# A change to a kernel

A Trainium2 kernel in Tile for eight cores. Each change is traced through the code before it is run; then its result is given, and at the end why.

## The inputs

From the reference program:

~~~python
D_MODEL = 1024
BATCH = 1
SEQ = 256
DEPTH = 4
N_MIXERS = 3
MOBA_HEADS = 8
MOBA_HEAD_DIM = D_MODEL // MOBA_HEADS
MOBA_BLOCK = 256
MOBA_TOPK = 3
MOBA_Q_BLOCK = 64
SCONV_WIDTH = 3
GDN_HEADS = 8
GDN_HEAD_DIM = D_MODEL // GDN_HEADS
GDN_CONV_WIDTH = 4
GDN_CHUNK = 64
FFN_DIM = 2816
FFN_CONV_WIDTH = 3
NORM_EPS = 1e-6
NEG_INF = -1e30
N_MOBA = (DEPTH + 2) // 3
N_SCONV = (DEPTH + 1) // 3
N_GDN = DEPTH // 3
kernel_name = 'hybrid_moba_shortconv_gdn_convffn'
_drawn_inputs = setup_float32
def setup_float32(seed: int = 0) -> dict:
    key = jax.random.key(0)
    ks = jax.random.split(key, 24)
    f32 = jnp.float32
    d = D_MODEL
    def dense(k, shape):
        return jax.random.normal(k, shape, f32) * (shape[-2] ** -0.5)
    def gain(k, shape):
        return 1.0 + 0.02 * jax.random.normal(k, shape, f32)
    def conv(k, shape):
        return jax.random.normal(k, shape, f32) * (shape[-2] ** -0.5)
    dt = jnp.exp(jax.random.uniform(ks[14], (N_GDN, GDN_HEADS), f32, math.log(1e-3), math.log(1e-1)))
    return {
        'x': jax.random.normal(ks[0], (BATCH, SEQ, d), f32),
        'mix_norm': gain(ks[1], (DEPTH, d)),
        'ffn_norm': gain(ks[2], (DEPTH, d)),
        'final_norm': gain(ks[3], (d,)),
        'moba_w_qkv': dense(ks[4], (N_MOBA, d, 3 * d)),
        'moba_w_o': dense(ks[5], (N_MOBA, d, d)),
        'sconv_w_in': dense(ks[6], (N_SCONV, d, 3 * d)),
        'sconv_conv': conv(ks[7], (N_SCONV, SCONV_WIDTH, d)),
        'sconv_w_out': dense(ks[8], (N_SCONV, d, d)),
        'gdn_w_in': dense(ks[9], (N_GDN, d, 4 * d + 2 * GDN_HEADS)),
        'gdn_conv': conv(ks[10], (N_GDN, GDN_CONV_WIDTH, 3 * d)),
        'gdn_a_log': jnp.log(jax.random.uniform(ks[11], (N_GDN, GDN_HEADS), f32, 1.0, 16.0)),
        'gdn_dt_bias': dt + jnp.log(-jnp.expm1(-dt)),
        'gdn_norm': gain(ks[12], (N_GDN, GDN_HEAD_DIM)),
        'gdn_w_o': dense(ks[13], (N_GDN, d, d)),
        'ffn_w_up': dense(ks[15], (DEPTH, d, 2 * FFN_DIM)),
        'ffn_conv': conv(ks[16], (DEPTH, FFN_CONV_WIDTH, 2 * FFN_DIM)),
        'ffn_w_down': dense(ks[17], (DEPTH, FFN_DIM, d)),
    }
def setup_float32(seed=0):
    import zlib
    import numpy as np
    out = dict(_drawn_inputs(seed))
    spreads = {}
    factors = {}
    for name, (base, spread) in spreads.items():
        noise = np.random.default_rng([zlib.crc32(name.encode()), seed]).standard_normal(out[name].shape)
        drawn = base * np.exp(spread * noise) if base else spread * noise
        out[name] = jnp.asarray(drawn.astype(out[name].dtype))
    for name, factor in factors.items():
        out[name] = (out[name] * factor).astype(out[name].dtype)
    return out
def setup_inputs():
    return {k: jnp.asarray(v).astype(jnp.bfloat16) for k, v in setup_float32(0).items()}
~~~

## The kernel

This version passes the check below. Parts that the changes do not touch are left out, as marked.

~~~python
import bisect
import ml_dtypes
import numpy as np
import concourse.bass as bass
from concourse import mybir
BF = mybir.dt.bfloat16
F32 = mybir.dt.float32
F16 = mybir.dt.float16
ALU = mybir.AluOpType
AF = mybir.ActivationFunctionType
AX = mybir.AxisListType
D = 1024
SEQ = 256
NP = 2
PT = SEQ // NP
OT = PT // 8
FF = 2816
FS = FF // 8
OFF = (0, 128, 224)
EPS = 1e-6
NEG = -1e30
GROUPS = [list(range(8))]
LC = tuple(float(c) for c in np.polynomial.chebyshev.Chebyshev.interpolate(
    lambda t: np.log1p(t) / np.maximum(t, 1e-12), 4, domain=[0, 1]).convert(kind=np.polynomial.Polynomial).coef)
LEAD = (17.45, 16.59, -1.96, 2.98, -0.14, 0.8, 6.82, 3.15, 2.89, 0.76, 0.37, 6.11, 1.89, 0.88, 21.39, 19.96, -4.78, 1.23, -22.29, -26.42, 7.63, 6.4)
GUARD = 0.05
COLD = 5.2
LATE = 0.0
FLEX = {"S": 0.0, "V": 0.05, "G": 0.4}
MASKE = (0, 0, 0)
PSB = (4, 3)
CORES = ("core_a", "core_b", "hbm")
def input_shard_spec():
    return {
        "moba_w_o": (None, CORES, None),
        "sconv_w_out": (None, CORES, None),
        "gdn_w_o": (None, CORES, None),
        "ffn_w_down": (None, CORES, None),
    }
def _core_tables():
    t = np.zeros((8, 128, 392), np.float32)
    i = np.arange(128)[:, None]
    for r in range(8):
        for p, (a, n) in enumerate(((0, 128), (128, 256))):
            d = p * 128 + i - np.arange(n)[None, :]
            t[r, :, a:a + n] = np.where(d >= 0, -(2.0 ** -(r + 1)) * d, NEG)
        t[r, :, 384 + r] = 1.0
    return t.reshape(8 * 128, 392).astype(ml_dtypes.bfloat16)
def _tables():
    a = np.arange(128)[:, None]
    b = np.arange(128)[None, :]
    t = []
    for m in ((a // 4 == b // 4), (a // 4 != b // 4) & (a // 16 == b // 16), (a // 16 != b // 16)):
        t += [m * (b > a) * -1.0, m * (a > b) * -1.0]
    t.append((a <= b) * 1.0)
    return np.stack(t, axis=1).astype(ml_dtypes.bfloat16)
class LZ:
    def __init__(self, k, root, shape, fn, key=None):
        self.k, self.root, self.shape, self.fn, self.key = k, root, tuple(shape), fn, key
    def get(self):
        return self.fn()
    def __getitem__(self, i):
        return LZ(self.k, self.root, np.broadcast_to(np.int8(0), self.shape)[i].shape, lambda: self.fn()[i], self.key)
    def on(self, key):
        return LZ(self.k, self.root, self.shape, self.fn, key)
    def unsqueeze(self, i):
        sh = list(self.shape)
        sh.insert(i, 1)
        return LZ(self.k, self.root, sh, lambda: self.fn().unsqueeze(i), self.key)
    def to_broadcast(self, sh):
        return LZ(self.k, self.root, sh, lambda: self.fn().to_broadcast(sh), self.key)
    def rearrange(self, pat, **kw):
        lhs, rhs = pat.split("->")
        def parse(t):
            out, cur = [], None
            for w in t.replace("(", " ( ").replace(")", " ) ").split():
                if w == "(":
                    cur = []
                elif w == ")":
                    out.append(cur)
                    cur = None
                elif cur is None:
                    out.append([w])
                else:
                    cur.append(w)
            return out
        size = dict(kw)
        for grp, n in zip(parse(lhs), self.shape):
            free = [w for w in grp if w not in size]
            known = 1
            for w in grp:
                known *= size.get(w, 1)
            for w in free:
                size[w] = n // known
        sh = []
        for grp in parse(rhs):
            n = 1
            for w in grp:
                n *= size[w]
            sh.append(n)
        return LZ(self.k, self.root, sh, lambda: self.fn().rearrange(pat, **kw), self.key)
class Root:
    def __init__(self, kind, tag, nbufs, dt):
        self.kind, self.tag, self.nbufs, self.dt = kind, tag, nbufs, dt
        self.ops, self.last_w, self.readers = [], {}, {}
        self.last_any = None
        self.prev = None
class Op:
    def __init__(self, eng, dur, lat, fn, name):
        self.eng, self.dur, self.lat, self.fn, self.name = eng, dur, lat, fn, name
        self.preds, self.succs = {}, []
        self.new = []
        self.boost = self.late = 0.0
        self.xfer = 0.0
        self.roots = []
        self.accum = self.f32 = False
        self.flex = ""
class Eng:
    def __init__(self, k, name, real):
        self._k, self._n, self._r = k, name, real
    def __getattr__(self, f):
        def call(*a, **kw):
            return self._k.rec(self._n, self._r, f, a, kw)
        return call
class K:
    def __init__(self, tc, ins, outs):
        self.tc, self.nc, self.ins, self.out = tc, tc.nc, ins, outs[0]
        nc = self.nc
        self.n = self.st = 0
        self.ops, self.loads = [], []
        self.T, self.V, self.S, self.G = (Eng(self, n, e) for n, e in
                                          (("T", nc.tensor), ("V", nc.vector), ("S", nc.scalar), ("G", nc.gpsimd)))
        self.tagseq = {}
    def mk(self, kind, pool, shape, dt, name, tag, bufs):
# ... lines 135 to 138 left out
        def get():
            if not cell:
                cell.append(getattr(self, pool).tile(list(shape), dt, name=nm, tag=tag, bufs=bufs))
            return cell[0]
# ... lines 143 to 147 left out
    def ps(self, p=None):
        p = self.p if p is None else p
        return self.mk("ps", "psum", [128, 512], F32, "ps", f"ps{p}", PSB[p])
    def psb(self, p=None):
        p = self.p if p is None else p
        return self.mk("ps", "psum", [128, 1024], BF, "psb", f"ps{p}", PSB[p])
    def w(self, shape, dt, tag, bufs=1):
        return self.mk("sb", "work", shape, dt, tag, f"{tag}_{self.p}", bufs)
    def c(self, shape, dt, name, tag=None):
        return self.mk("sb", "const", shape, dt, name, tag or name, 1)
    def copy(self, out, in_, scale=None, engs="SV"):
        get = lambda v: v.get() if isinstance(v, LZ) else v
        kw = dict(out=out, in_=in_) if scale is None else dict(out=out, in_=in_, scale=scale)
        nc = self.nc
        def fn():
            o, i = out.get(), in_.get()
            if op.eng == "S":
                return nc.scalar.activation(out=o, in_=i, func=AF.Copy, **({} if scale is None else {"scale": get(scale)}))
            e = nc.vector if op.eng == "V" else nc.gpsimd
            if scale is None:
                return e.tensor_copy(out=o, in_=i)
            return e.tensor_scalar(out=o, in0=i, scalar1=get(scale), scalar2=None, op0=ALU.mult)
        op = Op(engs[0], 0, 0.14, fn, "copy")
        op.flex = engs
        reads = [in_] + ([scale] if isinstance(scale, LZ) else [])
        op.durs = {e: self.cost(e, ("tensor_copy" if scale is None else "tensor_scalar") if e != "S" else "activation", out, reads, kw)[0] for e in engs}
        op.dur = op.durs[engs[0]]
        op.p, op.st = self.p, self.st
        self.link(op, reads, [out])
        self.ops.append(op)
        return op
    def link(self, op, reads, writes):
# ... lines 180 to 184 left out
        def same(a, b):
            return a.eng == b.eng and not a.flex and not b.flex
        def dep(o, lat):
            if op.f32 and o.eng in "VSG" and lat:
                lat = 0.28
            if o is not op:
                op.preds[o] = max(op.preds.get(o, 0.0), lat)
        for z in reads:
            r = z.root
# ... lines 194 to 227 left out
    def cost(self, eng, f, out, reads, kw):
        def size(z):
            n = 1
            for v in z.shape[1:]:
                n *= v
            return n
        n = size(out)
        if eng == "T":
# ... lines 236 to 240 left out
            return max(0.024, n * 0.00049 + 0.003), 0.196
        ptr = sum(1 for a in ("scalar1", "scalar2", "scalar", "scale", "bias") if isinstance(kw.get(a), LZ))
        psum = any(z.root.kind == "ps" for z in reads)
        n = max([n] + [size(z) for z in reads if f == "tensor_reduce"])
# ... lines 245 to 280 left out
        def fn():
            cc = self.cc
            o, s = out.get(), send.get()
            inc = cc.remote_dma_broadcast_einops(o, s, remote_sem=cc.sems[i], **pattern)
            cc.wait_inc(cc.sems[i], inc, acquire=[o])
# ... lines 286 to 291 left out
    def load(self, out, in_, us, eng="sync", more=()):
        op = Op("SP", 0.05, 0.95, None, "load")
        op.xfer = us
        op.q = eng
        op.fn = lambda: getattr(self.nc, eng).dma_start(out=out.get(), in_=in_)
        self.link(op, [], [out] + list(more))
        self.loads.append(op)
        return op
    def schedule(self, rounds=4):
# ... lines 301 to 304 left out
        for o in allops:
            for q in o.preds:
                q.succs.append(o)
        for o in ops:
# ... lines 309 to 311 left out
        while stack:
            o = stack.pop()
            order.append(o)
            for q in o.preds:
                st[q] -= 1
                if st[q] == 0:
                    stack.append(q)
        for o in order:
            o.tail = o.dur + (o.xfer + 0.4 if o.name == "xchg" else 0) + max([s.tail + s.preds[o] for s in o.succs], default=0.0)
        top = {}
        for o in ops:
# ... lines 323 to 335 left out
    def simulate(self):
        def ready(o):
            t = 0.0
            for q, lat in o.preds.items():
                t = max(t, q.fin + lat + (1.5 if q.name == "load" and q.start > 14.0 else 0.0))
            return t
        free = dict.fromkeys("TVSG", 0.0)
# ... lines 343 to 345 left out
        for o in self.ops:
            npred[o] = sum(1 for q in o.preds if q.name != "load")
            if npred[o] == 0:
                for e in o.flex or o.eng:
# ... lines 350 to 361 left out
        def slot(o):
            t = 0.0
            for r in o.new:
                if r in alloc:
                    continue
                if tag_alloc[r.tag] < r.idx and o.name != "load":
                    if not all(x.ops[0].name == "load" for x in self.tagseq[r.tag][tag_alloc[r.tag]:r.idx]):
                        return None
                if r.idx >= r.nbufs:
                    fr = free_at[r.tag]
                    if len(fr) < r.idx - r.nbufs + 1:
                        return None
                    t = max(t, fr[r.idx - r.nbufs])
            return t
# ... lines 376 to 430 left out
    def place(self):
# ... lines 432 to 434 left out
        for o in self.loads:
            rel = 0.0
            t = max(t, issue + 0.46 if o.q == "sync" else t)
            for r in o.roots:
                if r.idx >= r.nbufs:
                    old = self.tagseq[r.tag][r.idx - r.nbufs]
                    rel = max(rel, self.freed[old] + 0.3)
            for q, lat in o.preds.items():
                if q.name != "load":
                    rel = max(rel, q.fin + lat)
# ... lines 445 to 459 left out
    def warm(self):
        W, COLS, N = 0.853, 1250, 128
        pe = sorted((o for o in self.ops if o.eng == "T"), key=lambda o: o.start)
        out = []
        def fn():
            return self.nc.tensor.matmul(self.scr.get()[:, 0:N], lhsT=self.warmrhs.get()[:, 0:128], rhs=self.warmrhs.get()[:], start=True, stop=True)
        end = pe[-1].start
# ... lines 467 to 487 left out
    def emit(self):
# ... lines 489 to 492 left out
        for i, o in enumerate(self.loads):
# ... lines 494 to 501 left out
            o.anchor = a
            t = max(prev, want, max([q.fin for q in o.preds if q.name != "load"], default=0.0),
                    max([self.freed[r.prev] for r in o.roots if r.prev is not None and r.idx >= r.nbufs], default=0.0))
            if a is None and want < 3.0:
# ... lines 506 to 516 left out
        for t, _, _, o in evs:
            b = o.fn()
            if o.name == "load":
                if o.anchor is not None and hasattr(o.anchor, "b"):
                    self.tc.add_manual_dep(b.ins, o.anchor.b.ins.name, mybir.DependencyInfo(
# ... lines 522 to 524 left out
    def setup(self):
        nc, ins, G = self.nc, self.ins, self.G
# ... lines 527 to 529 left out
        G.affine_select(out=self.ident[:], in_=self.ident[:], compare_op=ALU.not_equal, fill=1.0,
                        base=0, pattern=[[-1, 128]], channel_multiplier=1)
# ... lines 532 to 540 left out
        G.memset(self.epsr[:], (128.0 * EPS) ** 0.5)
        self.identf = self.c([128, 128], F32, "identf")
        G.tensor_copy(out=self.identf[:], in_=self.ident[:])
        self.onesf = self.c([128, 128], F32, "onesf")
        G.memset(self.onesf[:], 1.0)
        self.onec = self.c([128, 3], BF, "onec")
        G.memset(self.onec.on(2)[:, 2:3], 128.0)
        G.memset(self.onec.on(0)[:, 0:1], 1.0 / 1024.0)
        G.memset(self.onec.on(1)[:, 1:2], 1.0)
        pid = self.pid
        x = ins["x"]
# ... lines 552 to 566 left out
        for p in range(NP):
            self.load(self.xown_r.on(p)[p * OT:(p + 1) * OT, :],
                      x[0].rearrange("(p r t) d -> p (r t) d", p=NP, r=8)[p, bass.ds(pid * OT, OT), :], 0.1)
        pid = self.pid
        self.grow2 = self.c([84, 128], BF, "grow2")
# ... lines 572 to 587 left out
    def load_qkv(self, j):
        self.wqkv[j] = self.c([128, 8, 3, 128], BF, "wqkv")
        src = self.ins["moba_w_qkv"][j].rearrange("(k p) (g n) -> p k g n", p=128, g=3)
        for g in (0, 2, 1):
            if j == 0 and g == 1:
                self.load(self.xrow[1][:], self.ins["x"][0, PT:2 * PT, :], 0.76)
            for h in range(4 if j else 2):
                n = 2 if j else 4
                self.load(self.wqkv[j].on((g, h * n // 2))[:, n * h:n * h + n, g, :], src[:, n * h:n * h + n, g, bass.ds(self.pid * 128, 128)], 0.73 * n / 4,
                          more=() if j else (self.wqkv[j].on((g, 2 * h + 1)),))
    def load_wo(self, key, name, j):
        self.wo[key] = t = self.c([128, D], BF, f"wo_{name}")
        for h in range(2):
            self.load(t.on(h)[:, 512 * h:512 * h + 512], self.ins[name][j][:, 512 * h:512 * h + 512], 0.4)
# ... lines 602 to 615 left out
    def load_sc(self):
        self.wsc = self.c([128, 8, 3, 128], BF, "wsc")
        src = self.ins["sconv_w_in"][0].rearrange("(k p) (g n) -> p k g n", p=128, g=3)
        for g in (1, 2, 0):
            for h in range(2):
                self.load(self.wsc.on((g, 2 * h))[:, 4 * h:4 * h + 4, g, :], src[:, 4 * h:4 * h + 4, g, bass.ds(self.pid * 128, 128)], 0.73,
                          more=(self.wsc.on((g, 2 * h + 1)),))
        self.load_wo("sconv", "sconv_w_out", 0)
    def load_gdn_small(self):
        nc, pid, ins = self.nc, self.pid, self.ins
        gw = ins["gdn_w_in"][0].rearrange("(k p) n -> p k n", p=128)
        self.wba = self.c([128, 8, 16], BF, "wba")
        self.load(self.wba[:], gw[:, :, 4096:4112], 0.45)
        tabs = nc.inline_tensor(_tables(), name="gdn_tab")
        self.tab = self.c([128, 7, 128], BF, "tab")
        self.load(self.tab[:], tabs[:, :, :], 0.9)
        self.gab = self.c([128, 2], BF, "gab")
        self.load(self.gab.on(0)[:, 0:1], ins["gdn_a_log"][0:1, bass.ds(pid, 1)].to_broadcast([128, 1]), 0.06)
        self.load(self.gab.on(1)[:, 1:2], ins["gdn_dt_bias"][0:1, bass.ds(pid, 1)].to_broadcast([128, 1]), 0.06)
    def load_gdn(self):
        pid, ins = self.pid, self.ins
        self.wgd = self.c([128, 8, 4, 128], BF, "wgd")
        gw = ins["gdn_w_in"][0].rearrange("(k p) n -> p k n", p=128)
        for g in range(4):
            for h in range(4):
                self.load(self.wgd.on((g, h))[:, 2 * h:2 * h + 2, g, :], gw[:, 2 * h:2 * h + 2, bass.ds(pid * 128 + g * 1024, 128)], 0.365)
        self.load_wo("gdn", "gdn_w_o", 0)
    def prep(self):
        T, V, G = self.T, self.V, self.G
        self.gT = self.c([128, 76], F32, "gT")
        pt = self.psb(0)
        T.transpose(pt[:, 0:32], self.growm[:], self.ident[0:32, 0:32])
        V.tensor_copy(out=self.gT.on(0)[:, 0:32], in_=pt[:, 0:32])
    def prep2(self):
        T, V, G = self.T, self.V, self.G
        pt = self.psb(0)
        T.transpose(pt[:, 0:44], self.grow[:], self.ident[0:44, 0:44])
        self.copy(self.gT.on(1)[:, 32:76], pt[:, 0:44])
        self.xs = [self.c([128, 8, OT], F32, f"xs{p}") for p in range(NP)]
        pt = self.psb(0)
        for c in range(8):
            T.transpose(pt[:, c * 32:(c + 1) * 32], self.xown_r[:, c * 128:(c + 1) * 128], self.ident[0:32, 0:32])
        ptv = pt[:, 0:256].rearrange("p (c q t) -> p c q t", c=8, q=NP)
        for p in range(NP):
            self.copy(self.xs[p][:], ptv[:, :, p, :])
    def prep3(self):
        T, V, G = self.T, self.V, self.G
        self.cT = self.c([128, 84], F32, "cT")
        pt = self.psb(0)
        T.transpose(pt[:, 0:84], self.grow2[0:84, :], self.ident[0:84, 0:84])
        self.copy(self.cT[:], pt[:, 0:84])
        self.cTh = self.c([128, 84], F32, "cTh")
        V.tensor_scalar(out=self.cTh[:], in0=self.cT[:], scalar1=0.5, scalar2=None, op0=ALU.mult)
        self.ub = [self.c([128, 6, 2 + SEQ], BF, f"ub{i}") for i in range(2)]
        for u in self.ub:
            G.memset(u.on("z")[:, :, 0:2], 0.0)
        self.cx = self.c([128, 2 + SEQ], BF, "cx")
        G.memset(self.cx.on("z")[:, 0:2], 0.0)
        self.gbuf = self.c([128, 3, 3 + SEQ], BF, "gbuf")
        G.memset(self.gbuf.on("z")[:, :, 0:3], 0.0)
        self.S1 = self.c([128, 128], BF, "S1")
        self.sel16 = self.c([OT, OT, 4], F32, "sel16")
        G.tensor_copy(out=self.sel16[:], in_=self.identf[0:OT, 0:OT].unsqueeze(2).to_broadcast([OT, OT, 4]))
    def diag(self, out, col, src):
        return self.copy(out, self.ident[:], src[:, col:col + 1], "VS")
    def diag_ffn(self, l):
        self.dff[l] = self.c([128, 3, 6, 128], BF, f"dff{l % 3}")
        for g in range(2):
            for j in range(3):
                for k in range(3):
                    q = l * 6 + k * 2 + g
                    self.diag(self.dff[l].on((k, g, j))[:, k, g * 3 + j, :], 24 * j + q, self.cTh if g == 0 else self.cT).late = 3.0 if l == 3 else 0.0
    def diag_sc(self):
        self.dsc = self.c([128, 3, 128], BF, "dsc")
        for k in range(3):
            self.diag(self.dsc.on(k)[:, k, :], 72 + k, self.gT.on(1))
    def diag_gd(self):
        self.dgd = self.c([128, 4, 3, 128], BF, "dgd")
        for s in range(3):
            for k in range(4):
                self.diag(self.dgd.on((k, s))[:, k, s, :], 72 + k * 3 + s, self.cTh)
    def slot(self, p):
        i = self.nx[p] % 4
        self.nx[p] += 1
        b = self.xb[p]
        def half(f):
            return LZ(self, self.ring(("x", p, i, f)), [128, 8, 64], lambda: b.get()[:, i, f])
        return [half(0), half(1)]
    def rslot(self, p):
        i = self.nr[p] % 4
        self.nr[p] += 1
        b = self.rb[p]
        return LZ(self, self.ring(("r", p, i)), [128, 8, OT], lambda: b.get()[:, i])
    def ring(self, key):
        return self.rings.setdefault(key, Root("sb", key, 99, BF))
    def gather(self, send, r, us):
        self.xchg(r, send, dict(repeat="R p f -> S p R f"), us)
        return r
    def gbc(self, gi, n, f=None):
        g = self.gT.on(0 if gi < 4 else 1)
        a, m = (gi * 8, 8) if f is None else (gi * 8 + 4 * f, 4)
        return g[:, a:a + m].unsqueeze(2).to_broadcast([128, m, n])
    def rsq(self, out, in_, n=1):
        np_ = out.shape[0]
        self.V.tensor_scalar(out=out, in0=in_, scalar1=EPS, scalar2=None, op0=ALU.add)
        self.G.tensor_tensor(out=out, in0=out, in1=self.mhalf[0:np_, 0:n], op=ALU.pow)
    def mm2(self, out, a, b):
        return self.T.matmul(out, lhsT=a, rhs=b, start=True, stop=True)
    def first_norm(self, p):
        T, V, S = self.T, self.V, self.S
        xr = self.xrow[p]
        h = self.slot(p)
        for b in range(2):
            pt = self.psb()
            for c in range(4):
                T.transpose(pt[:, c * 128:(c + 1) * 128], xr[:, (4 * b + c) * 128:(4 * b + c + 1) * 128], self.ident[:])
            hv = h[b].rearrange("p r (c t) -> p c r t", c=4)
            if b == 0:
                V.tensor_tensor(out=hv, in0=pt[:, 0:512].rearrange("p (c r t) -> p c r t", c=4, r=8),
                                in1=self.gT.on(0)[:, 0:4].unsqueeze(2).unsqueeze(3).to_broadcast([128, 4, 8, OT]), op=ALU.mult)
            else:
                for c in range(4):
                    S.activation(out=hv.on(c)[:, c], in_=pt[:, c * 128:(c + 1) * 128].rearrange("p (r t) -> p r t", r=8),
                                 func=AF.Copy, scale=self.gT.on(0)[:, 4 + c:5 + c])
        junk = self.w([128, D], BF, "junk")
        rs = self.w([128, 1], F32, "rs0")
        S.activation(out=junk[:], in_=xr[:], func=AF.Square, scale=1.0 / 32.0, accum_out=rs[:])
        self.rsq(rs[:], rs[:])
        dg = self.w([128, 128], F32, "gz")
        V.tensor_scalar(out=dg[:], in0=self.identf[:], scalar1=rs[:, 0:1], scalar2=None, op0=ALU.mult)
        pb = self.ps()
        self.mm2(pb[:, 0:128], self.onesf[:], dg[:])
        rb = self.rslot(p)
        self.copy(rb, pb[:, 0:128].rearrange("p (r t) -> p r t", r=8))
        return h, rb
    def reduce(self, p, rs, gi, last=False):
        T, V, S = self.T, self.V, self.S
        xs = self.xs[p]
        sq = self.w([128, 8, OT], BF, "sq")
        h = None if last else self.slot(p)
        for f in range(2):
            pr = self.ps()
            for r in range(8):
                T.matmul(pr[:, 0:64], lhsT=self.ident[:], rhs=rs[f][:, r, :], start=(r == 0), stop=(r == 7))
            xf = xs.on(f)[:, 4 * f:4 * f + 4, :]
            V.tensor_tensor(out=xf.rearrange("p c t -> p (c t)"), in0=pr[:, 0:64], in1=xf.rearrange("p c t -> p (c t)"), op=ALU.add)
            if not last:
                xg = self.w([128, 4, OT], BF, f"xg{f}")
                V.tensor_tensor(out=xg[:], in0=xf, in1=self.gbc(gi, OT, f), op=ALU.mult)
                self.gather(xg[:].rearrange("p c t -> p (c t)"), h[f], 0.38)
        if last:
            xg = self.w([128, 2, OT, 4], F32, "xgl")
            for f in range(2):
                V.tensor_tensor(out=xg.on(f)[:, f].rearrange("p t c -> p c t"), in0=xs[:].rearrange("p (c f) t -> p f c t", f=2)[:, f],
                                in1=self.gT.on(1)[:, gi * 8:gi * 8 + 8].rearrange("p (c f) -> p f c", f=2)[:, f].unsqueeze(2).to_broadcast([128, 4, OT]),
                                op=ALU.mult)
        S.activation(out=sq[:], in_=xs[:], func=AF.Square)
        pst = self.ps()
        for c in range(8):
            T.matmul(pst[0:OT, 0:1], lhsT=sq[:, c, :], rhs=self.onec.on(0)[:, 0:1], start=(c == 0), stop=(c == 7)).late = 0.0 if c else LATE
        rst = self.w([OT, 1], F32, "rst")
        self.rsq(rst[:], pst[0:OT, 0:1])
        pb = self.ps()
        if last:
            self.mm2(pb[0:64, 0:1], self.sel16[:].rearrange("p t c -> p (t c)"), rst[:])
            rcol = self.w([64, 1], F32, "rcol")
            self.copy(rcol[:], pb[0:64, 0:1])
            return xg, rcol
        dg = self.w([OT, OT], F32, "dg16")
        V.tensor_scalar(out=dg[:], in0=self.identf[0:OT, 0:OT], scalar1=rst[:, 0:1], scalar2=None, op0=ALU.mult)
        self.mm2(pb[:, 0:OT], self.onesf[0:OT, :], dg[:]).late = LATE
        sr = self.w([128, OT], F32, "srs")
        self.copy(sr[:], pb[:, 0:OT])
        rb = self.gather(sr[:], self.rslot(p), 0.19)
        return h, rb
    def scale(self, out, in_, rb, n):
        self.V.tensor_tensor(out=out, in0=in_.rearrange("p (n t) -> p n t", n=n),
                             in1=rb.rearrange("p r t -> p (r t)").unsqueeze(1).to_broadcast([128, n, PT]), op=ALU.mult)
    def hc(self, h, c):
        return h[c // 4][:, :, (c % 4) * OT:(c % 4 + 1) * OT]
    def proj_w(self, h, wfun, ntile, out):
        for i in range(ntile):
            for k in range(8):
                self.T.matmul(out(i).rearrange("p (a b) -> p a b", a=8), lhsT=wfun(k, i), rhs=self.hc(h, k),
                              start=(k == 0), stop=(k == 7))
    def out_proj(self, p, lhs, rhs_list):
        rs = self.slot(p)
        for f in range(2):
            send = self.w([128, 8, 64], BF, f"ysend{f}")
            for b in range(2):
                py = self.ps()
                for c2 in range(2):
                    c = f * 4 + b * 2 + c2
                    for j, rhs in enumerate(rhs_list):
                        self.T.matmul(py[:, c2 * 128:(c2 + 1) * 128], lhsT=lhs(j, c), rhs=rhs,
                                      start=(j == 0), stop=(j == len(rhs_list) - 1))
                o = send.on(b).rearrange("p s (c t) -> p c s t", c=4)[:, b * 2:(b + 1) * 2]
                i = py[:, 0:256].rearrange("p (c s t) -> p c s t", c=2, s=8)
                self.copy(o, i)
            self.xchg(rs[f], send[:], dict(rearrange="R p S f -> S p R f"), 0.38)
        return rs
    def ffn(self, l, p, hr):
        h, rb = hr
        V, S, T = self.V, self.S, self.T
        wup, wdn, ub = self.wup[l], self.wdn[l], self.ub[l % 2]
        t0 = 2 + p * PT
        prev = "z" if p == 0 else p - 1
        pc = []
        for g in range(2):
            pg = self.ps()
            self.proj_w(h, lambda k, i: wup.on((g, k // 2))[:, k, g, OFF[i]:OFF[i] + 128], 3, lambda i: pg[:, i * 128:(i + 1) * 128])
            self.scale(ub.on((p, g))[:, 3 * g:3 * g + 3, t0:t0 + PT], pg[:, 0:384], rb, 3)
        for g in range(2):
            o = self.ps()
            pc.append(o)
            for j in range(3):
                for k in range(3):
                    src = ub.on((p, g))[:, g * 3 + j, t0 - 2 + k:t0 - 2 + k + PT]
                    T.matmul(o[:, j * 128:(j + 1) * 128], lhsT=self.dff[l].on((k, g, j))[:, k, g * 3 + j, :],
                             rhs=src, start=(k == 0), stop=(k == 2))
            if p > 0:
                self.extra(o, ub.on((p - 1, g)))
        cg, cu = pc
        th = self.w([128, 384], F32, "th")
        S.activation(out=th[:], in_=cg[:, 0:384], func=AF.Tanh)
        sg = self.w([128, 384], F32, "sg")
        V.scalar_tensor_tensor(out=sg[:], in0=th[:], scalar=1.0, in1=cg[:, 0:384], op0=ALU.add, op1=ALU.mult)
        act = self.w([128, 3, 128], BF, "act")
        V.tensor_tensor(out=act[:].rearrange("p j t -> p (j t)"), in0=sg[:], in1=cu[:, 0:384], op=ALU.mult)
        return self.out_proj(p, lambda j, c: wdn.on((j, c // 4))[:, j, c * 128:(c + 1) * 128], [act[:, j, :] for j in range(3)])
    def extra(self, out, read):
        for o in out.root.ops:
            if o.eng == "T":
                for q in read.root.last_w.get(read.key), :
                    if q is not None and q is not o:
                        o.preds[q] = max(o.preds.get(q, 0.0), q.lat)
                read.root.readers.setdefault(read.key, []).append(o)
    def moba(self, j, p, hr):
        h, rb = hr
        V, S, T = self.V, self.S, self.T
# ... lines 856 to 872 left out
        ls = self.w([128, 1], F32, "ls")
        S.activation(out=pe[:, 0:n], in_=s[:, 0:n], func=AF.Exp, bias=nm[:, 0:1], accum_out=ls[:])
        rl = self.w([128, 1], F32, "rl")
        V.reciprocal(out=rl[:], in_=ls[:])
# ... lines 877 to 879 left out
        T.transpose(pv[:, 0:128], vT, self.ident[:])
        self.copy(v.on(p)[:, p, :], pv[:, 0:128])
        pt = self.psb()
        for b in range(p + 1):
# ... lines 884 to 887 left out
        pT = self.w([128, SEQ], BF, "pT")
        self.copy(pT[:, 0:n], pt[:, 0:n])
        po = self.ps()
        for b in range(p + 1):
            T.matmul(po[:, 0:128], lhsT=v.on(b)[:, b, :], rhs=pT[:, b * 128:(b + 1) * 128], start=(b == 0), stop=(b == p))
        o = self.w([128, 128], BF, "o")
        self.copy(o[:], po[:, 0:128])
        wo = self.wo[f"moba{j}"]
        return self.out_proj(p, lambda _, c: wo.on(c // 4)[:, c * 128:(c + 1) * 128], [o[:]])
    def sconv(self, p, hr):
        h, rb = hr
        V, T = self.V, self.T
# ... lines 900 to 905 left out
        V.tensor_tensor(out=self.cx.on(p)[:, t0:t0 + PT], in0=cxb[:, 0, :], in1=cxb[:, 1, :], op=ALU.mult)
        pc = self.ps()
        for k in range(3):
            T.matmul(pc[:, 0:128], lhsT=self.dsc.on(k)[:, k, :], rhs=self.cx.on(p)[:, t0 - 2 + k:t0 - 2 + k + PT], start=(k == 0), stop=(k == 2))
        if p > 0:
            self.extra(pc, self.cx.on(p - 1))
        y = self.w([128, 128], BF, "o")
        V.tensor_tensor(out=y[:], in0=cxb[:, 2, :], in1=pc[:, 0:128], op=ALU.mult)
        wo = self.wo["sconv"]
        return self.out_proj(p, lambda _, c: wo.on(c // 4)[:, c * 128:(c + 1) * 128], [y[:]])
    def gdn_prep(self):
        G = self.G
        selm = self.c([128, 16, 8], F32, "selm")
        G.tensor_tensor(out=selm[:], in0=self.wba[:].rearrange("p k (g r) -> p (k g) r", g=2),
                        in1=self.ctab[:, 384:392].unsqueeze(1).to_broadcast([128, 16, 8]), op=ALU.mult).late = 8.0
        sel = self.c([128, 16], F32, "wbsel")
        self.V.tensor_reduce(out=sel[:], in_=selm[:], axis=AX.X, op=ALU.add)
        self.wbx = self.c([128, 8, 128], BF, "wbx")
        self.V.memset(self.wbx[:], 0.0)
        self.V.tensor_copy(out=self.wbx[:, :, 0:2], in_=sel[:].rearrange("p (k g) -> p k g", g=2))
        self.ident16 = self.c([128, 128], F16, "ident16")
        G.tensor_copy(out=self.ident16[:], in_=self.ident[:])
        self.idid = self.c([128, 2, 128], F16, "idid")
        G.tensor_copy(out=self.idid[:], in_=self.ident[:].unsqueeze(1).to_broadcast([128, 2, 128]))
        self.epsq = self.c([128, 2], F32, "epsq")
        G.memset(self.epsq.on(0)[:, 0:1], 128.0 * EPS)
        G.memset(self.epsq.on(1)[:, 1:2], EPS)
        self.nega = self.c([128, 1], F32, "nega")
        self.S.activation(out=self.nega[:], in_=self.gab.on(0)[:, 0:1], func=AF.Exp).late = 8.0
        G.tensor_scalar(out=self.nega[:], in0=self.nega[:], scalar1=-1.0, scalar2=None, op0=ALU.mult)
        self.dtb = self.c([128, 1], F32, "dtb")
        G.tensor_copy(out=self.dtb[:], in_=self.gab.on(1)[:, 1:2]).late = 8.0
    def gates(self, p, h, rb):
        V, S, T, G = self.V, self.S, self.T, self.G
        pg = self.ps()
        for k in range(8):
            T.matmul(pg[:, 0:128].rearrange("p (a b) -> p a b", a=8), lhsT=self.wbx[:, k, :],
                     rhs=self.hc(h, k), start=(k == 0), stop=(k == 7))
        gl = self.w([2, 128], F32, "gl")
        V.tensor_tensor(out=gl[:], in0=pg[0:2, 0:128], in1=rb[0:2].rearrange("p r t -> p (r t)"), op=ALU.mult)
        pl = self.ps()
        self.mm2(pl[:, 0:2], gl[:], self.identf[0:2, 0:2])
        tn = self.w([128, 1], F32, "tn")
        S.activation(out=tn[:], in_=pl[:, 0:1], func=AF.Tanh, scale=0.5)
        u = self.w([128, 1], F32, "u")
        S.activation(out=u[:], in_=pl[:, 1:2], func=AF.Abs, bias=self.dtb[:, 0:1])
        S.activation(out=u[:], in_=u[:], func=AF.Exp, scale=-1.0)
        zz = self.w([128, 1], F32, "zz")
        V.tensor_scalar(out=zz[:], in0=pl[:, 1:2], scalar1=self.dtb[:, 0:1], scalar2=0.0, op0=ALU.add, op1=ALU.max)
        beta = self.w([128, 1], F32, "beta")
        V.tensor_scalar(out=beta[:], in0=tn[:], scalar1=0.5, scalar2=0.5, op0=ALU.mult, op1=ALU.add)
        y = self.w([128, 1], F32, "ylog")
        V.tensor_scalar(out=y[:], in0=u[:], scalar1=LC[4], scalar2=LC[3], op0=ALU.mult, op1=ALU.add)
        V.tensor_tensor(out=y[:], in0=y[:], in1=u[:], op=ALU.mult)
        for c in (2, 1, 0):
            V.scalar_tensor_tensor(out=y[:], in0=y[:], scalar=LC[c], in1=u[:], op0=ALU.add, op1=ALU.mult)
        e = self.w([128, 1], F32, "elog")
        S.activation(out=e[:], in_=y[:], func=AF.Exp, scale=-1.0)
        V.scalar_tensor_tensor(out=e[:], in0=u[:], scalar=1.0, in1=e[:], op0=ALU.add, op1=ALU.mult)
        V.scalar_tensor_tensor(out=y[:], in0=e[:], scalar=-1.0, in1=y[:], op0=ALU.add, op1=ALU.add)
        V.tensor_scalar(out=zz[:], in0=y[:], scalar1=zz[:, 0:1], scalar2=self.nega[:, 0:1], op0=ALU.add, op1=ALU.mult)
        return beta, zz
    def decays(self, p, zz):
        V, S, T, G = self.V, self.S, self.T, self.G
        tg = self.w([128, 128], F32, "tg")
        V.tensor_scalar(out=tg[:], in0=self.tab[:, 6, :], scalar1=zz[:, 0:1], scalar2=None, op0=ALU.mult)
        pc = self.ps()
        self.mm2(pc[:, 128:129], tg[:], self.onesf[:, 0:1])
        self.mm2(pc[:, 0:128], self.onesf[:], tg[:])
        ncg = self.w([128, 1], F32, "ncg")
        V.tensor_scalar(out=ncg[:], in0=pc[:, 128:129], scalar1=-1.0, scalar2=None, op0=ALU.mult)
        dec = self.w([128, 2, 128], F32, "dec")
        V.tensor_scalar(out=dec.on(0)[:, 0, :], in0=pc[:, 0:128], scalar1=ncg[:, 0:1], scalar2=0.0, op0=ALU.add, op1=ALU.min)
        S.activation(out=dec.on(1)[:, 1, :], in_=pc[:, 0:128], func=AF.Relu, bias=ncg[:, 0:1])
        S.activation(out=dec.on(0)[:, 0, :], in_=dec.on(0)[:, 0, :], func=AF.Exp)
        S.activation(out=dec.on(1)[:, 1, :], in_=dec.on(1)[:, 1, :], func=AF.Exp, scale=-1.0)
        er = None
        if p > 0:
            er = self.w([128, 128], F32, "er")
            S.activation(out=er[:], in_=pc[:, 0:128], func=AF.Exp)
        md = []
        for m, e in enumerate(MASKE):
            o = self.w([128, 2, 128], BF if e == 2 else F32, f"md{m}")
            (V if e else G).tensor_tensor(out=o[:], in0=dec[:], in1=self.tab[:, 2 * m:2 * m + 2, :], op=ALU.mult)
            md.append(o)
        return ncg, dec, er, md
    def inverse(self, p, pk, md):
        V, S, T, G = self.V, self.S, self.T, self.G
        idt = self.ident16
        def cp(e, out, in_):
            self.copy(out, in_)
        def masked(m, tag):
            o = self.w([128, 2, 128], F16, tag)
            V.tensor_tensor(out=o[:].rearrange("p a b -> p (a b)"), in0=pk[:, 0:256], in1=md[m][:].rearrange("p a b -> p (a b)"), op=ALU.mult)
            return o
        def pair(e, tag, terms, add=None):
            ps = self.ps()
            for i in range(2):
                o = ps[:, i * 128:(i + 1) * 128]
                if add is not None:
                    T.matmul(o, lhsT=idt[:], rhs=add[:, i, :], start=True, stop=False)
                T.matmul(o, lhsT=terms[i][0], rhs=terms[i][1], start=add is None, stop=True)
            out = self.w([128, 2, 128], F16, tag)
            cp(e, out[:].rearrange("p a b -> p (a b)"), ps[:, 0:256])
            return out
        def one(e, tag, a, b, dt=F16, add=None):
            ps = self.ps()
            if add is not None:
                T.matmul(ps[:, 0:128], lhsT=idt[:], rhs=add, start=True, stop=False)
            T.matmul(ps[:, 0:128], lhsT=a, rhs=b, start=add is None, stop=True)
            out = self.w([128, 128], dt, tag)
            cp(e, out[:], ps[:, 0:128])
            return out
        Q = masked(0, "Q")
        O1 = masked(1, "O1")
        O2 = masked(2, "O2")
        E = one(S, "E", Q[:, 1, :], Q[:, 0, :])
        ps = self.ps()
        T.matmul(ps[:, 0:256], lhsT=idt[:], rhs=self.idid[:].rearrange("p a b -> p (a b)"), start=True, stop=False)
        T.matmul(ps[:, 0:256], lhsT=idt[:], rhs=Q[:].rearrange("p a b -> p (a b)"), start=False, stop=False)
        for i, (a, b) in enumerate((((idt, E), (Q[:, 1, :], E)), ((E, idt), (E, Q[:, 1, :])))):
            for n, (x, y) in enumerate((a, b)):
                T.matmul(ps[:, i * 128:(i + 1) * 128], lhsT=x[:], rhs=y[:], start=False, stop=(i == 1 and n == 1))
        P = self.w([128, 2, 128], F16, "P")
        cp(S, P[:].rearrange("p a b -> p (a b)"), ps[:, 0:256])
        R = pair(S, "R", [(O1[:, 1, :], P[:, 0, :]), (P[:, 0, :], O1[:, 1, :])])
        E = one(S, "E", R[:, 1, :], R[:, 0, :])
        M = pair(V, "M", [(P[:, 1, :], R[:, 0, :]), (R[:, 0, :], P[:, 1, :])], P)
        P = pair(S, "P", [(M[:, 1, :], E[:]), (E[:], M[:, 1, :])], M)
        R = pair(S, "R", [(O2[:, 1, :], P[:, 0, :]), (P[:, 0, :], O2[:, 1, :])])
        R2 = pair(S, "R2", [(R[:, 1, :], R[:, 0, :]), (R[:, 0, :], R[:, 1, :])])
        M = pair(V, "M", [(P[:, 1, :], R[:, 0, :]), (R[:, 0, :], P[:, 1, :])], P)
        E = one(S, "E", R2[:, 1, :], R2[:, 0, :])
        M2 = pair(V, "M2", [(M[:, 1, :], R2[:, 0, :]), (R2[:, 0, :], M[:, 1, :])], M)
        return one(S, "TT", M2[:, 1, :], E[:], BF, M2[:, 0, :])
    def gdn(self, p, hr):
        h, rb = hr
        V, S, T, G = self.V, self.S, self.T, self.G
        pp = self.ps()
        self.proj_w(h, lambda k, i: self.wgd.on((i, k // 2))[:, k, i, :], 3, lambda i: pp[:, i * 128:(i + 1) * 128])
# ... lines 1046 to 1048 left out
        beta, zz = self.gates(p, h, rb)
        pc = self.ps()
        for i in range(3):
            for k in range(4):
                T.matmul(pc[:, i * 128:(i + 1) * 128], lhsT=self.dgd.on((k, i))[:, k, i, :], rhs=gb.on(p)[:, i, t0 - 3 + k:t0 - 3 + k + PT],
                         start=(k == 0), stop=(k == 3))
        if p > 0:
            self.extra(pc, gb.on(p - 1))
        ncg, dec, er, md = self.decays(p, zz)
        pz = self.ps()
        self.proj_w(h, lambda k, i: self.wgd.on((3, k // 2))[:, k, 3, :], 1, lambda i: pz[:, 0:128])
        z = self.w([128, 128], F32, "zg")
        self.scale(z[:].unsqueeze(1), pz[:, 0:128], rb, 1)
        th = self.w([128, 384], F32, "th")
        S.activation(out=th[:], in_=pc[:, 0:384], func=AF.Tanh)
        qs = self.w([128, 384], BF, "sgb")
        V.scalar_tensor_tensor(out=qs[:], in0=th[:], scalar=1.0, in1=pc[:, 0:384], op0=ALU.add, op1=ALU.mult)
        sq = self.w([128, 256], BF, "gsq")
        S.activation(out=sq[:], in_=qs[:, 0:256], func=AF.Square)
        pn = self.ps()
        self.mm2(pn[:, 0:1], sq[:, 0:128], self.onec.on(2)[:, 2:3])
        self.mm2(pn[:, 1:2], sq[:, 128:256], self.onec.on(1)[:, 1:2])
        rn = self.w([128, 2], F32, "rn")
        V.tensor_tensor(out=rn[:], in0=pn[:, 0:2], in1=self.epsq[:], op=ALU.add)
        G.tensor_tensor(out=rn[:], in0=rn[:], in1=self.mhalf[:], op=ALU.pow)
# ... lines 1074 to 1077 left out
        kt, kbt, qt = (qkt.on(i)[:, i, :] for i in range(3))
        self.copy(kt, ptr[:, 128:256], rn[:, 1:2])
        V.tensor_scalar(out=kbt, in0=ptr[:, 128:256], scalar1=rn[:, 1:2], scalar2=beta[:, 0:1], op0=ALU.mult, op1=ALU.mult)
        self.copy(qt, ptr[:, 0:128], rn[:, 0:1])
        vbt = self.w([128, 128], BF, "vbt")
        self.copy(vbt[:], ptr[:, 256:384], beta[:, 0:1])
        pqk = self.psb()
        for i, a in enumerate((kt, kbt, qt)):
            T.transpose(pqk[:, i * 128:(i + 1) * 128], a, self.ident[:])
        qk = self.w([128, 3, 128], BF, "qk")
        self.copy(qk[:].rearrange("p a b -> p (a b)"), pqk[:, 0:384])
        kn, kb, qn = (qk[:, i, :] for i in range(3))
        pk = self.ps()
        self.mm2(pk[:, 0:128], kn, kb)
        self.mm2(pk[:, 128:256], kb, kn)
        self.mm2(pk[:, 256:384], kn, qn)
        TT = self.inverse(p, pk, md)
        at = self.w([128, 128], BF, "attT")
        V.tensor_tensor(out=at[:], in0=pk[:, 256:384], in1=dec.on(0)[:, 0, :], op=ALU.mult)
        G.affine_select(out=at[:], in_=at[:], compare_op=ALU.is_ge, fill=0.0, base=0, pattern=[[1, 128]], channel_multiplier=-1)
        gz = self.w([128, 128], F32, "gz")
        S.activation(out=gz[:], in_=z[:], func=AF.Tanh, scale=0.5)
        V.scalar_tensor_tensor(out=gz[:], in0=gz[:], scalar=1.0, in1=z[:], op0=ALU.add, op1=ALU.mult)
        G.tensor_scalar(out=gz[:], in0=gz[:], scalar1=self.gT.on(1)[:, 75:76], scalar2=0.5, op0=ALU.mult, op1=ALU.mult)
        vn = self.w([128, 128], BF, "vn")
        if p == 0:
            kd = self.w([128, 128], BF, "kd")
            G.tensor_scalar(out=kd[:], in0=kt, scalar1=dec.on(0)[:, 0, 127:128], scalar2=None, op0=ALU.mult)
            pu = self.ps()
            self.mm2(pu[:, 0:128], TT[:], vbt[:])
            self.copy(vn[:], pu[:, 0:128])
            pS = self.ps()
            self.mm2(pS[:, 0:128], kd[:], vn[:])
            self.copy(self.S1[:], pS[:, 0:128])
            po = self.ps()
            self.mm2(po[:, 0:128], at[:], vn[:])
            self.mm2(po[:, 128:129], self.onesf[0:1, :], self.epsr[0:1, 0:1])
        else:
            eg = self.w([128, 1], F32, "eg")
            S.activation(out=eg[:], in_=ncg[:], func=AF.Exp, scale=-1.0)
            kbg = self.w([128, 128], BF, "kd")
            G.tensor_scalar(out=kbg[:], in0=kbt, scalar1=eg[:, 0:1], scalar2=-1.0, op0=ALU.mult, op1=ALU.mult)
            qd = self.w([128, 128], BF, "qd")
            G.tensor_tensor(out=qd[:], in0=qn, in1=er[:], op=ALU.mult)
            pw = self.ps()
            self.mm2(pw[:, 0:128], kbg[:], TT[:])
            wT = self.w([128, 128], BF, "wT")
            self.copy(wT[:], pw[:, 0:128])
            pu = self.ps()
            T.matmul(pu[:, 0:128], lhsT=TT[:], rhs=vbt[:], start=True, stop=False)
            T.matmul(pu[:, 0:128], lhsT=wT[:], rhs=self.S1[:], start=False, stop=True)
            self.copy(vn[:], pu[:, 0:128])
            po = self.ps()
            e = self.mm2(po[:, 128:129], self.onesf[0:1, :], self.epsr[0:1, 0:1])
            T.matmul(po[:, 0:128], lhsT=qd[:], rhs=self.S1[:], start=True, stop=False)
            T.matmul(po[:, 0:128], lhsT=at[:], rhs=vn[:], start=False, stop=True)
        ssj = self.w([128, 129], F32, "ssj")
        so = self.w([128, 1], F32, "so")
        S.activation(out=ssj[:], in_=po[:, 0:129], func=AF.Square, scale=128.0 ** -0.5, accum_out=so[:])
        G.tensor_tensor(out=so[:], in0=so[:], in1=self.mhalf[:, 0:1], op=ALU.pow)
        og = self.w([128, 128], BF, "og")
        self.copy(og[:], po[:, 0:128], so[:, 0:1])
        pt = self.psb()
        T.transpose(pt[:, 0:128], og[:], self.ident[:])
# ... lines 1142 to 1144 left out
        return self.out_proj(p, lambda _, c: wo.on(c // 4)[:, c * 128:(c + 1) * 128], [oT[:]])
    def finish(self, p, xg, rcol):
        pt = self.ps()
        for f in range(2):
            self.mm2(pt[0:64, f * 128:(f + 1) * 128], xg[:, f].rearrange("p t c -> p (t c)"), self.identf[:])
        s = self.w([64, 256], BF, "hsend")
        self.copy(s[:], pt[0:64, 0:256], rcol[:, 0:1])
        b = self.fin[p]
        return self.gather(s[:], LZ(self, self.ring(("f", p)), [64, 8, 256], lambda: b.get()[:]), 0.73)
    def store(self, p, r):
        nc = self.nc
        dst = self.out[0].rearrange("(p r t) (c d) -> p (t c) r d", p=NP, r=8, d=256)[p]
        nc.sync.dma_start(out=dst, in_=r.get())
    def build(self):
# ... lines 1159 to 1168 left out
        def each(f):
            out = []
            for p in range(NP):
                self.p = p
                out.append(f(p))
            return out
        for l in range(4):
# ... lines 1176 to 1189 left out
            self.st = 3 + 2 * l
            hr = each(lambda p: self.reduce(p, rs[p], l + 1 if l < 3 else 8, last=(l == 3)))
        return each(lambda p: self.finish(p, *hr[p]))
    def run(self):
        tc, nc = self.tc, self.nc
        with tc.sbuf_pool(name="const", bufs=1) as self.const, \
                tc.sbuf_pool(name="work", bufs=1) as self.work, \
                tc.psum_pool(name="psum", bufs=1) as self.psum:
            NX = (8 * 5 - 2) * NP
            self.xb = [self.c([128, 4, 2, 8, 64], BF, f"xb{p}") for p in range(NP)]
            self.fin = [self.c([64, 8, 256], BF, f"fin{p}") for p in range(NP)]
            self.rb = [self.c([128, 4, 8, OT], F32, f"rb{p}") for p in range(NP)]
            self.rings = {}
            self.nx, self.nr, self.xi = [0, 0], [0, 0], 0
# ... lines 1204 to 1211 left out
def kernel(tc, ins, outs):
    K(tc, ins, outs).run()
~~~

## The check

Each version is built for the chip and then run in the instruction-level simulator with its race detector on. The run must end, and the outputs must be finite and agree with the reference within bounds. A version can fail by a data race, a semaphore race, a deadlock, NaN or inf, wrong values, a read of memory that it has not written, or a refusal by the build. The simulator fills memory that was never written with NaN and refuses most reads of bytes that still belong to an earlier tile. Tile gives a tile its slot at its first write; tiles of one tag take their slots in the order in which the code first writes them, while other ready work may be reordered; a deadlock over slots is found when the kernel is built.

## Change 1, to the kernel above

~~~diff
--- before.py
+++ after.py
@@ -674,8 +674,6 @@
         self.gbuf = self.c([128, 3, 3 + SEQ], BF, "gbuf")
         G.memset(self.gbuf.on("z")[:, :, 0:3], 0.0)
         self.S1 = self.c([128, 128], BF, "S1")
-        self.sel16 = self.c([OT, OT, 4], F32, "sel16")
-        G.tensor_copy(out=self.sel16[:], in_=self.identf[0:OT, 0:OT].unsqueeze(2).to_broadcast([OT, OT, 4]))
     def diag(self, out, col, src):
         return self.copy(out, self.ident[:], src[:, col:col + 1], "VS")
     def diag_ffn(self, l):
@@ -771,16 +769,18 @@
                                 op=ALU.mult)
         S.activation(out=sq[:], in_=xs[:], func=AF.Square)
         pst = self.ps()
+        if last:
+            for c in range(8):
+                T.matmul(pst[0:4 * OT, 0:1], lhsT=sq[:, c, :].unsqueeze(2).to_broadcast([128, OT, 4]), rhs=self.onec.on(0)[:, 0:1],
+                         start=(c == 0), stop=(c == 7))
+            rcol = self.w([4 * OT, 1], F32, "rcol")
+            self.rsq(rcol[:], pst[0:4 * OT, 0:1])
+            return xg, rcol
         for c in range(8):
             T.matmul(pst[0:OT, 0:1], lhsT=sq[:, c, :], rhs=self.onec.on(0)[:, 0:1], start=(c == 0), stop=(c == 7)).late = 0.0 if c else LATE
         rst = self.w([OT, 1], F32, "rst")
         self.rsq(rst[:], pst[0:OT, 0:1])
         pb = self.ps()
-        if last:
-            self.mm2(pb[0:64, 0:1], self.sel16[:].rearrange("p t c -> p (t c)"), rst[:])
-            rcol = self.w([64, 1], F32, "rcol")
-            self.copy(rcol[:], pb[0:64, 0:1])
-            return xg, rcol
         dg = self.w([OT, OT], F32, "dg16")
         V.tensor_scalar(out=dg[:], in0=self.identf[0:OT, 0:OT], scalar1=rst[:, 0:1], scalar2=None, op0=ALU.mult)
         self.mm2(pb[:, 0:OT], self.onesf[0:OT, :], dg[:]).late = LATE
@@ -976,13 +976,13 @@
         V.tensor_scalar(out=ncg[:], in0=pc[:, 128:129], scalar1=-1.0, scalar2=None, op0=ALU.mult)
         dec = self.w([128, 2, 128], F32, "dec")
         V.tensor_scalar(out=dec.on(0)[:, 0, :], in0=pc[:, 0:128], scalar1=ncg[:, 0:1], scalar2=0.0, op0=ALU.add, op1=ALU.min)
-        S.activation(out=dec.on(1)[:, 1, :], in_=pc[:, 0:128], func=AF.Relu, bias=ncg[:, 0:1])
+        relu = S.activation(out=dec.on(1)[:, 1, :], in_=pc[:, 0:128], func=AF.Relu, bias=ncg[:, 0:1])
         S.activation(out=dec.on(0)[:, 0, :], in_=dec.on(0)[:, 0, :], func=AF.Exp)
         S.activation(out=dec.on(1)[:, 1, :], in_=dec.on(1)[:, 1, :], func=AF.Exp, scale=-1.0)
         er = None
         if p > 0:
             er = self.w([128, 128], F32, "er")
-            S.activation(out=er[:], in_=pc[:, 0:128], func=AF.Exp)
+            S.activation(out=er[:], in_=pc[:, 0:128], func=AF.Exp).preds[relu] = 0.0
         md = []
         for m, e in enumerate(MASKE):
             o = self.w([128, 2, 128], BF if e == 2 else F32, f"md{m}")
~~~

### Trace

1. Hunks in order.
 - `prep3`: the constant `self.sel16` ([16, 16, 4] F32) and its GpSimd copy are removed.
 - `reduce`, `last` branch: eight matmuls now write `pst[0:64, 0:1]` (tag `ps{p}`) with a broadcast stationary operand. `rcol` (tag `rcol_p`, [64, 1] F32) is filled by `rsq`. The old one-column matmul into `pb`, its copy and the last call's `rst` go.
 - `decays`: the Relu op gets a name, and the `er` Exp receives `preds[relu] = 0.0`.

2. Is `sel16` read anywhere else? Its one printed reader was `self.mm2(pb[0:64, 0:1], self.sel16[:]...)`, which is removed in the same diff. Its source `self.identf` stays, and still serves `first_norm`, `gates` and `finish`. Parts of `setup`, `build` and others are left out, but nothing printed refers to the name. The removed GpSimd copy carried only its own dependencies, and its only consumer is gone too.

3. Do the shapes of the new matmul fit? `sq` is [128, 8, 16] BF. `sq[:, c, :]` is (128, 16), `unsqueeze(2)` gives (128, 16, 1), and `to_broadcast([128, OT, 4])` gives (128, 16, 4). `LZ` defines both methods and delays them to the real access pattern. The stationary operand therefore has 64 columns per partition, the moving operand `self.onec.on(0)[:, 0:1]` has one, and K is 128. `lhsT.T @ rhs` is [64, 1], and the output `pst[0:4 * OT, 0:1]` is [64, 1]. The count agrees.

4. Is a stationary operand with a zero inner step legal? The pattern is partition dim, then [1, 16], then [0, 4]. The Trainium skill's SBUF page describes an operand as one start address with step and count pairs, where dims after dim 0 are element steps along the partition. A zero step repeats an element inside the row, reaches no other partition and runs past no row end: the largest offset for c = 7 is 7·16 + 15 = 127, the last element of `sq`'s 128. The 64 columns are below the array's 128. Fast weight load applies at 128 columns, so its step condition does not arise. Both operands are BF and the output is F32 in PSUM. The skill names no ban on a zero step in a stationary operand. That silence alone does not settle what the builder's own shape test does with a three-dimensional `lhsT`. The printed code passes three-dimensional `rhs` from `hc`, with a three-dimensional `out`, but every other printed `lhsT` is two-dimensional. This remains a residual risk of refusal, with no printed line that produces one.

5. Is the column order right? Column m = 4t + c' holds `sq[:, c, t]`, for c' = 0..3. For c = 0, m = 0..3 carry t = 0; m = 28..31 carry t = 7; m = 60..63 carry t = 15. Summed over c = 0..7 with weight 1/1024, partition 4t + c' gets the mean square of token t over all 1024 channels. In `finish`, `xg[:, f].rearrange("p t c -> p (t c)")` puts token t, chunk c' at output partition 4t + c'. The scale `rcol[:, 0:1]` is applied per partition there, so each row meets its own token's value. The removed `sel16` selected t by the same (t c) layout. The values match the old algebra, with one fewer fp32 matmul hop.

6. Does accumulation work? c = 0 has `start=True`, c = 7 has `stop=True`, and 1..6 have neither. The output is 64 partitions, two whole quadrants, column 0 of one bank. The first matmul clears the bits on those quadrants and writes; the other seven add. No other group writes into this `pst` tile. MATMULs complete in program order by the skill's TensorE page, and all eight are recorded as writers of one tile. Could another op of the kernel's own scheduler reorder them? `link` is partly left out, but the recorded writes all go to the same root and key, as in the non-last loop of the same form; Tile also adds dependencies on the real accesses.

7. Who writes `rcol` before it is read? `self.rsq(rcol[:], pst[0:64, 0:1])` has `np_ = 64`. VectorE reads PSUM [64, 1], adds EPS and writes SBUF `rcol`. GpSimd then takes `rcol` and `self.mhalf[0:64, 0:1]`, both in SBUF, and writes `rcol` in place. No PSUM operand reaches GpSimd. `mhalf` must have 128 rows: `first_norm` calls `rsq` on [128, 1], and `gdn` uses `self.mhalf[:]` against `rn` of [128, 2]. Its write is in unprinted setup but both uses precede the last reduce. All 64 rows of `pst` were written by the eight matmuls, so no unwritten byte is read. The pow's input is a sum of squares plus EPS, hence positive, and no NaN arises.

8. Is the wait between GpSimd's pow and the reader in `finish` kept? `finish` reads `rcol` through `self.copy(s[:], pt[0:64, 0:256], rcol[:, 0:1])`, whose `reads` include the scale. The recorded last writer is now the GpSimd op. Tile tracks the RAW on the actual tile and supplies the semaphore. The engine may be S or V, with a per-partition F32 scalar on 64 partitions that start at 0, like `pt`.

9. Slots and deadlock. `pb = self.ps()` now comes after the early return, so the last call uses one `ps{p}` tile fewer per p. `mk` gives a tile on first write, and no tile is created without a writer on this path: `pst` is written and read, then freed. `rcol` is made once per p under tag `rcol_p`, so one buffer suffices. Does the missing `rst` of the last call matter? Earlier `rst` tiles keep their own readers, and one fewer successor waits for the slot. No new hold-and-wait appears: the eight matmuls need `sq`, which needs `xs`, all before `finish`.

10. A false lead to check: the cost model. Line `n = size(out)` uses the output's shape, here 1; the remaining T lines are left out. The visible return is `max(0.024, ...)`, affecting only the plan. `.late` is not set in the new loop, and `Op.__init__` sets `self.boost = self.late = 0.0`.

11. `decays`: does `S.activation(...)` return an op? `.late = 8.0` is set on such a result in `gdn_prep`, and `Op` has `preds` as a dict. The new entry says `er` follows Relu, both on S. Is a cycle possible? Relu is recorded earlier and depends on `pc` and `ncg`; none of its predecessors derives from `er`, whose only printed consumer is `qd`. `succs` is built from `preds` in `schedule`, after recording, so counts agree with releases. If `link` had stored a larger latency for this pair, 0.0 lowers only a planned time; Tile makes its own waits. For p = 0 `relu` is simply unused.

12. Does that ordering alter shared buffers? `er` and `dec` are separate tiles, both only read `pc`, and `pc` frees after all its readers. S is one in-order queue. Nothing is read earlier than before.

13. Weighing. No race, unwritten read, wrong layout or slot cycle was found. The riskiest new access is the step-0 stationary operand `sq[:, c, :].unsqueeze(2).to_broadcast([128, OT, 4])`. It is closed in values by the (t c) match in `finish`, and in form by the step/count encoding; a builder refusal of a three-dimensional `lhsT` is the one remaining possibility. The forecast is that the version will pass.

Verdict before the run: it passes the check (chance of passing: 82 in 100).

### Result

The version was refused by the build.

~~~text
AssertionError: matmul: the stationary operand (lhsT) lowers to [[128, 128], [1, 16], [0, 4]], which must be a [K, M] pattern with exactly one free dimension (got 3 dims including the partition dim); slice or rearrange lhsT so its free dims merge (the compiler back end: "RHS AP can only have one free dimension")
~~~

## Trying a fix

Steps 4 and 13 left this refusal open: `[1, 16], [0, 4]` are `sq`'s tokens and their fourfold broadcast, which cannot merge into M = 64. A repair can store the repetitions, in the Square itself, as each `lhsT` then has one [1, 64] dimension and `sel16` stays removed.

~~~diff
--- before.py
+++ after.py
@@ -750,5 +750,5 @@
         T, V, S = self.T, self.V, self.S
         xs = self.xs[p]
-        sq = self.w([128, 8, OT], BF, "sq")
+        sq = self.w([128, 8, OT, 4], BF, "sq4") if last else self.w([128, 8, OT], BF, "sq")
         h = None if last else self.slot(p)
         for f in range(2):
@@ -768,9 +768,9 @@
                                 in1=self.gT.on(1)[:, gi * 8:gi * 8 + 8].rearrange("p (c f) -> p f c", f=2)[:, f].unsqueeze(2).to_broadcast([128, 4, OT]),
                                 op=ALU.mult)
-        S.activation(out=sq[:], in_=xs[:], func=AF.Square)
+        S.activation(out=sq[:], in_=xs[:].unsqueeze(3).to_broadcast([128, 8, OT, 4]) if last else xs[:], func=AF.Square)
         pst = self.ps()
         if last:
             for c in range(8):
-                T.matmul(pst[0:4 * OT, 0:1], lhsT=sq[:, c, :].unsqueeze(2).to_broadcast([128, OT, 4]), rhs=self.onec.on(0)[:, 0:1],
+                T.matmul(pst[0:4 * OT, 0:1], lhsT=sq[:, c].rearrange("p t q -> p (t q)"), rhs=self.onec.on(0)[:, 0:1],
                          start=(c == 0), stop=(c == 7))
             rcol = self.w([4 * OT, 1], F32, "rcol")
~~~

Each slice `sq[:, c]` is now 64 adjacent BF elements that merge into one free dimension, in the order 4t + q that `finish` expects. The zero step moves to the Square's input, whose first two free dimensions can merge. The two `sq4` tiles take 2 KiB per partition against the 4 KiB that `sel16` gave up. A fault hidden behind the refusal, most likely in the left-out scheduler, is the remaining risk, and a small one. Chance of passing: 88 in 100.

The patched version passed the check.

The run confirms that an unbroadcast operand with one free dimension builds and that the values agree; it was not made on a chip. The patch cures the fault for the check, and the Square now writes 512 elements per partition instead of 128. The forecast's "against the 4 KiB that `sel16` gave up" is false: 16·4 F32 elements are 256 bytes per partition, so the patch adds more than the change freed. The Square itself need not store the repetitions: a separate copy into a stored tile would also give each `lhsT` one free dimension. The `er` hunk was not tested alone.

## Why change 1 failed

The rule that decides is the message's: the stationary operand must be a [K, M] pattern with exactly one free dimension. The two free dimensions here, of 16 and 4 elements, could merge only if the outer step equalled the inner step times the inner count, and 1 differs from 0·4. Before the change, `self.sel16[:].rearrange("p t c -> p (t c)")` had steps 4 and 1, with 4 = 1·4, so it merged into one run of 64.

On a chip. The build refuses this version, so no program exists and nothing reaches a chip.

The trace in hindsight. Step 4 asked the right question and left it unanswered. It observed that every other printed `lhsT` is two-dimensional, then spoke of a "residual risk of refusal, with no printed line that produces one", and step 13 let "the step/count encoding" close the form, yet kept the refusal as the one remaining possibility, and forecast a pass. That encoding is for operands in general and does not show that the stationary one may keep two free dimensions. Step 3 had likewise counted 16·4 as 64 columns without testing whether the dimensions merge.

The printed code pointed the other way. `finish` passes `xg[:, f].rearrange("p t c -> p (t c)")`, and the removed line flattened `sel16` in the same way, while moving operands such as `self.hc(h, k)` stay three-dimensional. Comparing 1 with 0·4 shows that no such flattening exists for the broadcast.

The token order of step 5 and the two whole quadrants of step 6 hold, and the patched version relies on both.

To carry over. When a change feeds a broadcast or stepped view to a matmul as `lhsT`, write out its step and count pairs and check that all free dimensions merge into one (which takes at least outer step = inner step × inner count). A three-dimensional `rhs` elsewhere in the kernel is no evidence that `lhsT` may be one.
